# A change to a kernel

A Trainium2 kernel in raw Bass. Each change is traced through the code before it is run; then its result is given, and at the end why.

## The inputs

From the reference program:

~~~python
D_MODEL = 2048
BATCH = 1
SEQ = 256
DEPTH = 1
N_MIXERS = 2
HEAD_DIM = 128
GDN_QK_HEADS = D_MODEL // HEAD_DIM
GDN_V_HEADS = 2 * GDN_QK_HEADS
GDN_CONV = 4
GDN_CHUNK = 64
GDN_DQK = GDN_QK_HEADS * HEAD_DIM
GDN_DV = GDN_V_HEADS * HEAD_DIM
GDN_CONV_CH = 2 * GDN_DQK + GDN_DV
GDN_IN = GDN_CONV_CH + GDN_DV + 2 * GDN_V_HEADS
NSA_Q_HEADS = D_MODEL // HEAD_DIM
NSA_KV_HEADS = NSA_Q_HEADS // 4
NSA_GROUP = NSA_Q_HEADS // NSA_KV_HEADS
N_BRANCH = 3
CMP_LEN = 32
CMP_STRIDE = 16
SLC_LEN = 64
SLC_TOP = 16
WINDOW = 512
NSA_QBLOCK = 64
NSA_DQ = NSA_Q_HEADS * HEAD_DIM
NSA_DKV = NSA_KV_HEADS * HEAD_DIM
NSA_IN = NSA_DQ + 6 * NSA_DKV + NSA_Q_HEADS * N_BRANCH
_FF_RAW = -(-8 * D_MODEL // 3)
D_FF = -(-_FF_RAW // 256) * 256
ROPE_THETA = 10000.0
POS_OFFSET_MAX = 32768
LN_EPS = 1e-5
NORM_EPS = 1e-6
ALPHA_DN = (2 * DEPTH) ** 0.25
BETA_DN = (8 * DEPTH) ** -0.25
CHUNK = 64
CONV_WIDTH = D_MODEL
CONV_K = 3
SSM_WIDTH = D_MODEL // 2
SSM_GROUP = 16
SSM_STATE = 64
def setup_inputs(seed=0):
    out = dict(first_inputs(seed))
    for name, value in second_inputs(seed + 1).items():
        if name != "x":
            out[name + "_2"] = value
    return out
def setup_inputs(seed=0):
    import zlib
    import numpy as np
    out = dict(_drawn_inputs(seed))
    spreads = {}
    factors = {'mod_b': 4.884,
     'ln_b': 3.617,
     'gdn_norm_w': 3.353,
     'norm_g_2': 5.887,
     'a_re_2': 64.0,
     'a_im_2': 64.0,
     'log_dt_2': 64.0,
     'b_re_2': 64.0,
     'b_im_2': 64.0,
     'c_re_2': 64.0,
     'c_im_2': 64.0,
     'b_glu_2': 200.0,
     'final_g_2': 22.039,
     'd_skip_2': 4.817,
     'w_glu_2': 7.005,
     'w_out_b_2': 4.262}
    for name, (base, spread) in spreads.items():
        noise = np.random.default_rng([zlib.crc32(name.encode()), seed]).standard_normal(out[name].shape)
        drawn = base * np.exp(spread * noise) if base else spread * noise
        out[name] = __import__('jax').numpy.asarray(drawn.astype(out[name].dtype))
    for name, factor in factors.items():
        out[name] = (out[name] * factor).astype(out[name].dtype)
    return out
~~~

## The kernel

This version passes the check below. Parts that the changes do not touch are left out, as marked.

~~~python
import math
from contextlib import ExitStack
import concourse.bass as bass
import concourse.mybir as mybir
F32 = mybir.dt.float32
F32R = mybir.dt.float32r
ALU = mybir.AluOpType
ACT = mybir.ActivationFunctionType
P = 128
T = 256
TT = T // P
D = 2048
KD = D // P
NH = 32
NQK = 16
NIT = NQK // 2
# ... lines 17 to 24 left out
LEVELS = (2, 4, 8, 16, 32)
BIG = -1.0e30
V_MODB, V_C, V_FG = 0, 96, 112
# ... lines 28 to 33 left out
PEO = order("ssq", "rows", "gram", "ktok", "t2", "x2", "tx2", "u2", "x4", "tx4", "u4", "x8",
            "tx8", "u8", "x16", "tx16", "u16", "x32", "tx32", "u32", "x64", "ux64", "v0", "md0", "s", "o0", "r",
            "qs", "v1", "o1", "md1")
VO = order("qn", "qkn", "dt", "lt", "lm", "at", "tc", "uc", *[f"{a}{s}" for s in LEVELS for a in ("x", "t")],
           "x64", "u64", "md0", "o0", "rhs1", "o1", "oz", "md1", "on", "og")
AO = order("rnq", "rn", "exp", "kg", "vtok", "z", *[f"u{s}" for s in LEVELS], "v0", "s", "qs", "v1", "qkv", "rstd")
GO = order("rowm")
LN_QSCALE = -0.5 * math.log(128.0)
N_VEC = 12
NCH = 24
N_GDN = NCH * (NIT + 1)
RING = 3
# ... lines 46 to 51 stand in the diff
CK_HYB = CK_FD + 8
CK_MIX = CK_HYB + 32
CK_GA = CK_MIX + 128
# ... lines 55 to 60 left out
W_GDN = 128 * (NIT + 1)
# ... lines 62 to 66 left out
def chunk_of(g, n):
    return FIRST[n] if isinstance(g, int) and g == 0 else (n // 8, n % 8)
# ... lines 69 to 80 left out
def opening_order():
    def mods(a, b):
        return [("mod", t) for t in range(a, b)]
# ... lines 84 to 87 left out
    return [
        chunk(0) + mods(9, 11) + chunk(1) + mods(11, 12) + chunk(2) + cols(2) + chunk(3) + mods(12, 16)
        + chunk(4) + cols(3) + chunk(5) + mods(16, 18),
        chunk(6) + mods(18, 19) + chunk(7) + mods(19, 20) + chunk(8) + cols(4) + chunk(9) + mods(20, 24)
        + chunk(10) + cols(5) + chunk(11) + mods(24, 26),
        chunk(12) + mods(26, 28) + chunk(13) + cols(6) + chunk(14) + mods(28, 29) + chunk(15) + mods(29, 32) + cols(7)
# ... lines 94 to 96 left out
def loads_order():
    def beside(first, until, *at):
        return [x for t in range(first, until) for x in [("mod", t)] + [("chunk", n) for n, m in at if m == t]]
# ... lines 100 to 107 left out
def build(nc, A, out):
    ctx = ExitStack()
    with ctx:
        def sb(name, shape, dt=F32):
            return ctx.enter_context(nc.sbuf_tensor(name, shape, dt))
        def sem(name):
            return ctx.enter_context(nc.semaphore(name))
# ... lines 115 to 120 left out
        vc = sb("vc", [P, 640])
        cwv = vc[:, V_CW:V_CW + 256].rearrange("p (a t) -> p a t", a=4)
        identc = masks[:, 5, 0:64]
        pick2 = masks[0:2 * NH, 5, 64:64 + NH]
        modt = sb("modt", [P, 96])
        cst = sb("cst", [P, 4])
        sc1p = sb("sc1p", [P, KD])
        condt = sb("condt", [P, KD])
# ... lines 129 to 134 left out
        ARENA = 31900
        arena_at = nc.sbuf_base
        arena = sb("arena", [P, ARENA])
        at = [0]
        def take(*shape):
# ... lines 140 to 142 left out
            v = arena[:, at[0]:at[0] + n]
            at[0] += n
            assert at[0] <= ARENA, at
# ... lines 146 to 151 left out
        mw = [take(4, 512) for _ in range(2)]
        acc = take(2, 512)
        mod_at = [at[0] + 2048 * i for i in range(3)]
        pend = take(8, T)
# ... lines 156 to 161 stand in the diff
        Tb = take(8, P)
        Xc = Xb.rearrange("p a b -> p (a b)")[:, 0:512].rearrange("p (n t) -> p n t", t=64)
        Ub = take(8, P)
# ... lines 165 to 167 left out
        db_at = at[0]
        dTb = take(8, P)
        lTb = take(8, P)
        mod_at.append(at[0])
        aTb = take(8, P)
        vtok = take(8, P)
        kg_at = at[0]
        kg0 = take(VH, P)
        vn0 = take(VH, P)
        vn1, rhs1, ob, oz = kg0, vn0, dTb, lTb
# ... lines 178 to 184 left out
        ssq = take(8)
        rstd = take(8)
        sel = rstd[:, 0:1]
# ... lines 188 to 193 stand in the diff
        alog = take(4)
        def over(name, byte, *shape):
            return nc.alloc_sbuf_tensor_at(name, [P, *shape], F32R, offset=byte)
# ... lines 197 to 208 left out
        res = arena[:, A1:B1].rearrange("p (t n) -> p t n", t=TT)
        at[0] = 0
# ... lines 211 to 214 left out
        lnb_at = at[0]
        xs = arena[:, 0:TT * D].rearrange("p (t n) -> p t n", t=TT)
        assert TT * D == lnb_at
        g_row, b_row = take(D), take(D)
        assert at[0] == A1
        at[0] = B2
        sqo = arena[:, B1:B1 + 512]
        sqj = arena[:, lnb_at:lnb_at + 1024]
# ... lines 223 to 230 left out
        small_at = at[0]
# ... lines 232 to 238 left out
        at[0] = -(-at[0] // 8) * 8
        wx_at = at[0]
# ... lines 241 to 248 left out
        at[0] = 0
# ... lines 250 to 256 left out
        at[0] = B1
# ... lines 258 to 285 left out
        at[0] = 0
# ... lines 287 to 289 left out
        at[0] = gb_at
# ... lines 291 to 309 left out
        pg = [ctx.enter_context(nc.psum_tensor(f"pg{i}", [P, 1024], F32)) for i in range(2)]
        pd = [ctx.enter_context(nc.psum_tensor(f"pd{i}", [P, 1024], F32)) for i in range(2)]
# ... lines 312 to 323 left out
        s_mw = [sem(f"s_mw{i}") for i in range(2)]
# ... lines 325 to 337 left out
        s_acc = sem("s_acc")
        s_pe = sem("s_pe")
        s_v = sem("s_v")
# ... lines 341 to 360 left out
        s_fin = sem("s_fin")
        s_half = sem("s_half")
# ... lines 363 to 368 stand in the diff
        s_lc = sem("s_lc")
        s_ck = sem("s_ck")
# ... lines 371 to 379 left out
        s_ap = sem("s_ap")
# ... lines 381 to 420 left out
            def link(ins):
                n[0] += 1
                ins.then_inc(own, 1)
                eng.wait_ge(own, n[0])
# ... lines 425 to 429 left out
        mod_w = A["mod_w"][0].rearrange("(k p) n -> p k n", p=P)
# ... lines 431 to 440 left out
        def _(sp):
            def mod_load(t):
                if t >= 6:
                    sp.wait_ge(s_md, t - 5)
                k, ch = 4 * (t % 4), MOD_SEQ[t // 4]
                sp.dma_start(wm[t % 6], mod_w[:, k:k + 4, ch * 512:(ch + 1) * 512]).then_inc(s_mod[t % 6], 16)
            def gdn_load(g, c):
                sp.wait_ge(s_low, g * NCH + (c + 1))
                grp, kp = chunk_of(g, c)
                dst, k = wraw[c % 4], slice(2 * kp, 2 * kp + 2)
                if grp == 0:
                    sp.dma_start(dst[:, :, 0:256], w_in[:, k, bass.ds(g * 256 + GQ, 256)]).then_inc(s_w[c % 4], 16)
                    sp.dma_start(dst[:, :, 256:512], w_in[:, k, bass.ds(g * 256 + GK, 256)]).then_inc(s_w[c % 4], 16)
                else:
                    sp.dma_start(dst, w_in[:, k, bass.ds(g * 512 + (GV if grp == 1 else GZ), 512)]).then_inc(s_w[c % 4], 16)
# ... lines 456 to 468 left out
            for c in range(NCH):
                sp.wait_ge(s_low, NIT * NCH + (c + 1))
# ... lines 471 to 476 left out
            def load(j, per, c, src):
# ... lines 478 to 480 left out
                sp.dma_start(wraw[c % 4], src).then_inc(s_w[c % 4], 16)
            def loads(j, per, c, w, first, n, cols=0):
                for t in range(n):
                    src = w[:, 2 * t:2 * t + 2, first:]
                    load(j, per, c + t, src[:, :, bass.ds(cols, 512)])
# ... lines 486 to 525 left out
        def _(pool):
            link, restart = chain(pool, s_gg)
            def mod_load(base, t):
                pool.wait_ge(s_acc, base + (t - 1))
# ... lines 530 to 535 stand in the diff
                    .then_inc(s_low, 1)
            link(nc.gpsimd.memset(ident[:], 0.0))
            nc.gpsimd.affine_select(out=ident[:], in_=ident[:], compare_op=ALU.not_equal, fill=1.0, base=0,
# ... lines 539 to 547 left out
            nc.gpsimd.affine_select(out=mneg[:], in_=mneg[:], compare_op=ALU.is_ge, fill=BIG, base=0,
                                    pattern=[[1, P]], channel_multiplier=-1).then_inc(s_cst, 1)
            for s, m in [(1, m1t)] + list(msk.items()):
# ... lines 551 to 556 left out
                link(nc.gpsimd.affine_select(out=v, in_=v, compare_op=ALU.is_ge, fill=0.0, base=-lo,
                                             pattern=[[-2 * s, nb], [0, s]], channel_multiplier=1))
                nc.gpsimd.affine_select(out=v, in_=v, compare_op=ALU.is_ge, fill=0.0, base=hi,
                                        pattern=[[2 * s, nb], [0, s]], channel_multiplier=-1).then_inc(s_cst, 1)
            def batch(it, last=False):
                restart()
                rows = gcT[0:2 * NH, 0:P].unsqueeze(1).broadcast_to([2 * NH, VH, P])
                pick = pick2[:, bass.ds(it * VH, VH)].unsqueeze(2).broadcast_to([2 * NH, VH, P])
                nc.gpsimd.tensor_tensor(rowm[0:2 * NH], rows, pick, ALU.mult).then_inc(s_g, 1)
                for t in range(1, 22):
# ... lines 567 to 573 stand in the diff
                        low(it + 2, t)
                        if t < 2:
                            mod_load(it * 8 + 40, t)
# ... lines 577 to 584 left out
            for t in range(2):
                mod_load(32, t)
            with pool.Fori(0, NIT - 1) as j:
                batch(j)
# ... lines 589 to 594 stand in the diff
            with nc.allow_non_contiguous_dma("small parameters"):
                pool.dma_start(araw[0:PAIRS, 0, :], A["a_re_2"][0].rearrange("(r g) p -> r (g p)", g=2)).then_inc(s_raw, 16)
                pool.dma_start(araw[0:PAIRS, 1, :], A["a_im_2"][0].rearrange("(r g) p -> r (g p)", g=2)).then_inc(s_raw, 16)
# ... lines 598 to 603 stand in the diff
                            pool.dma_start(craw[c][q:q + 16, :, 64 * g:64 * g + 64],
                                           A[f"c_{nm}_2"][0].rearrange("(t i g) c p -> i g c t p", i=4, g=2)[i, g])\
                                .then_inc(s_craw[c], 16)
# ... lines 607 to 626 left out
            def row_load(dst, src, sem):
                pool.dma_start(dst, src.unsqueeze(0).broadcast_to([P, D])).then_inc(sem, 16)
# ... lines 629 to 660 left out
            nc.gpsimd.tensor_copy(arena[:, 0:2048], early).then_inc(s_pw, 1)
            pool.wait_ge(s_pw, 1)
            pool.wait_ge(s_ap, 7)
            pool.wait_ge(s_ut, 1)
            pool.sem_inc(s_tab, 1)
# ... lines 666 to 683 left out
        def _(pe):
            def tr(dst, src):
                n = src.shape[0]
                return nc.tensor.transpose(dst, src, ident[0:n, 0:n])
            pe.wait_ge(s_cst, 1)
            pe.wait_ge(s_c, 16)
            tr(pd[1][:, 0:KD], cstage).then_inc(s_p0, 1)
# ... lines 691 to 708 left out
            for t, n in enumerate(V_ROWS):
                dst = pd[0][:, 512 + t * P:512 + t * P + n] if t < 4 else pd[1][:, 512:512 + n]
# ... lines 711 to 732 left out
            pe.sem_inc(s_pk, RING)
            pe.sem_inc(s_ck, 4)
            def gchunk(g, c):
# ... lines 736 to 744 left out
                bank, first, last = pg[grp % 2], kp == 0, kp == 7
# ... lines 746 to 769 left out
            def ochunk(c):
                if c == 12:
                    pe.wait_ge(s_cd, NIT * 2)
                pe.wait_ge(s_low, NIT * NCH + (c + 5))
# ... lines 774 to 776 left out
                for h in range(TT):
                    if c == 0:
                        pe.wait_ge(s_zo, 2 * NIT - 1 + h)
# ... lines 780 to 816 left out
            def delta(it):
                bp, bv, ba, bg = it * len(PEO), it * len(VO), it * len(AO), it * len(GO)
                def V(name): pe.wait_ge(s_v, bv + VO[name])
                def Ac(name): pe.wait_ge(s_a, ba + AO0 + AO[name])
                pe.wait_ge(s_sq1, it + 1)
                if it:
                    pe.wait_ge(s_v, bv - len(VO) + VO["md1"])
# ... lines 824 to 828 left out
                m.then_inc(s_pe, 1)
# ... lines 830 to 836 left out
                m.then_inc(s_pe, 1)
                yield
                if it:
                    pe.wait_ge(s_v, bv)
# ... lines 841 to 847 left out
                m.then_inc(s_pe, 1)
# ... lines 849 to 853 left out
                m.then_inc(s_pe, 1)
# ... lines 855 to 876 left out
                m.then_inc(s_pe, 1)
                yield
                par = 1
                def x_step(s):
# ... lines 881 to 889 left out
                    m.then_inc(s_pe, 1)
# ... lines 891 to 894 left out
                for s in LEVELS:
# ... lines 896 to 906 left out
                    m.then_inc(s_pe, 1)
# ... lines 908 to 922 left out
                    t.then_inc(s_pe, 1)
# ... lines 924 to 933 left out
                m.then_inc(s_pe, 1)
# ... lines 935 to 937 left out
                def mod_flip(i):
                    pe.wait_ge(s_acc, it * 8 + 36 + 4 * i)
                    for q in range(4):
                        m = tr(pd[0][:, 512 + q * P:512 + (q + 1) * P], acc[:, i, q * P:(q + 1) * P])
                    m.then_inc(s_pe, 1)
                for h in range(VH):
                    m = nc.tensor.matmul(pd[0][:, h * P:(h + 1) * P], Ub[:, h, :], vtok[:, h, :], start=True, stop=True)
                m.then_inc(s_pe, 1)
                mod_flip(0)
# ... lines 947 to 950 left out
                m.then_inc(s_pe, 1)
                for h in range(VH):
                    m = nc.tensor.matmul(pd[1][:, 512 + h * P:512 + (h + 1) * P], aTb[:, h, :], vn0[:, h, :],
                                         start=True, stop=True)
                m.then_inc(s_pe, 1)
# ... lines 956 to 960 left out
                m.then_inc(s_pe, 1)
                V("md0")
# ... lines 963 to 965 left out
                m.then_inc(s_pe, 1)
# ... lines 967 to 971 left out
                m.then_inc(s_pe, 1)
                yield
                Ac("v1")
                Ac("qs")
                for h in range(VH):
# ... lines 977 to 983 stand in the diff
                    for h in range(VH):
                        m = tr(pdv(1)[:, c, h], oz[:, c * VH + h, :])
# ... lines 986 to 996 stand in the diff
                    project(c)
                    if c not in pause:
# ... lines 999 to 1001 left out
            for j in range(1, NIT - 1):
                steps = beside(delta(j), steps, lambda c: gchunk(j + 1, c))
            steps = beside(delta(NIT - 1), steps, ochunk)
            def chunk(j, per, c, bank, act, k0, first, last):
                pe.wait_ge(s_lc, j * per + (c + 5))
                s = c % 4
                for n in range(4):
                    for k in range(2):
                        for i, (w, x) in enumerate(((wh, 0), (wh, 1), (wl, 0))):
                            m = nc.tensor.matmul(bank[:, n * T:(n + 1) * T], w[s][:, k, n * P:(n + 1) * P],
                                                 act[x][:, k0 + k, :], skip_group_check=True,
                                                 start=(first and k == 0 and i == 0 and n % 2 == 0),
                                                 stop=(last and k == 1 and i == 2))
                m.then_inc(s_ck, 1)
            def tchunk(j, per, c, bank, act, k0, first, last, halfway=None):
                pe.wait_ge(s_lc, j * per + (c + 5))
                s = c % 4
                for h in range(TT):
                    for k in range(2):
                        for i, (x, w) in enumerate(((0, wh), (0, wl), (1, wh))):
                            m = nc.tensor.matmul(halves(bank)[:, h, :], act[x][:, k0 + k, h * P:(h + 1) * P],
                                                 w[s][:, k, :], skip_group_check=True,
                                                 start=(first and k == 0 and i == 0),
                                                 stop=(last and k == 1 and i == 2))
# ... lines 1026 to 1033 left out
            def row_of(bank, col):
                for k in range(8):
                    m = nc.tensor.matmul(bank[:, k * P:(k + 1) * P], modt[:, col + k:col + k + 1].broadcast_to([P, P]),
# ... lines 1037 to 1043 left out
            for t in range(CK_FF):
                g, k, last = out_chunk(t)
                if t < 8:
                    pe.wait_ge(s_os, k // 2 + 1)
                elif t == 8:
                    pe.wait_ge(s_ev, 1)
                elif t == 24:
                    pe.wait_ge(s_ev, 2)
                tchunk(0, 0, t, pg[g % 2], o_s, 2 * k, g >= 2 and k == 0, last, s_mid if t == CK_FF - 1 else None)
                if t == 0:
                    next(steps)
                if t == 2:
                    pe.wait_ge(s_v, NIT * len(VO))
# ... lines 1057 to 1059 left out
                if t == 15:
                    pe.wait_ge(s_ap, 1)
# ... lines 1062 to 1064 left out
                    for c in range(3):
                        m = tr(pd[0][:, c * PAIRS:(c + 1) * PAIRS], araw[0:PAIRS, c, :])
                    m.then_inc(s_pp, 1)
                    for c in range(8):
                        m = tr(pd[1][:, c * P:(c + 1) * P], craw[1][:, c, :])
                    m.then_inc(s_pp, 1)
                if t == 19:
                    pe.wait_ge(s_craw[0], 128)
                    pe.wait_ge(s_ap, 2)
# ... lines 1074 to 1079 stand in the diff
                    for i in range(2):
                        for c in range(8):
                            m = tr(pd[i][:, c * P:(c + 1) * P],
                                   bbar[i][:, 4 * c:4 * c + 4, :].rearrange("p a b -> p (a b)"))
                    m.then_inc(s_pp, 1)
            def flip(n, p, src, bank):
                pe.wait_ge(s_xn, 5 * n + p + 1)
                for k in range(*PIECES[p]):
                    for h in range(TT):
                        m = tr(bank[:, k % 4 * T + h * P:k % 4 * T + (h + 1) * P], src[:, h, k * P:(k + 1) * P])
                m.then_inc(s_tr, 1)
            pe.wait_ge(s_ap, 7)
# ... lines 1092 to 1096 left out
            pe.wait_ge(s_ap, 9)
            flip(0, 2, res, pd[1])
            def normed(n, t, src, bank):
                if t == 2:
                    flip(n, 3, src, bank)
                if t == 4:
                    pe.wait_ge(s_hx, 5 * n + 2)
                    flip(n, 4, src, pd[0])
# ... lines 1105 to 1114 left out
            def hidden_flip(it, bank):
                pe.wait_ge(s_hm, it + 1)
                for k in range(4):
                    for h in range(TT):
                        m = tr(bank[:, k * T + h * P:k * T + (h + 1) * P], halves(fl(hgt))[:, h, k * P:(k + 1) * P])
# ... lines 1120 to 1170 left out
            pe.sem_inc(s_yp, 8)
# ... lines 1172 to 1257 left out
        def _(act):
# ... lines 1259 to 1261 left out
            with nc.allow_non_contiguous_dma("small vectors"):
# ... lines 1263 to 1283 left out
                for dst, src in rows:
                    act.dma_start(dst, src).then_inc(s_vec, 16)
            nc.scalar.preload_act_table_set("silu_and_others")
            act.wait_ge(s_p0, 1)
            a(condt[:], pd[1][:, 0:KD], ACT.Silu).then_inc(s_a0, 1)
            act.wait_ge(s_p0, 2)
            a(vc[:, 0:512], pd[0][:, 512:1024], ACT.Copy).then_inc(s_a0, 1)
            a(vc[:, 512:V_DSK + 8], pd[1][:, 512:V_DSK + 8], ACT.Copy).then_inc(s_a0, 1)
            def mod_row(s):
                act.wait_ge(s_md, 4 * (s + 1))
                a(acc[:, s % 2, :], pd[0][:, 0:512], ACT.Copy).then_inc(s_mr, 1)
# ... lines 1295 to 1334 left out
            def gate_tokens():
                act.wait_ge(s_p0, 8)
                at = lambda t: pd[0][:, 512 + t * NH:512 + (t + 1) * NH]
                a(tk[:, 0:5, :].rearrange("p a b -> p (a b)"), pd[0][:, 512:512 + 5 * NH], ACT.Copy).then_inc(s_a0, 1)
                a(tk[:, 5, :], at(4), ACT.Copy, scale=-1.0).then_inc(s_a0, 1)
                a(tk[:, 6, :], at(5), ACT.Copy).then_inc(s_a0, 1)
# ... lines 1341 to 1357 left out
            def silu_qk(g):
                act.wait_ge(s_cd, g * 2 + 1)
                a(qk.rearrange("p a b -> p (a b)"), pend[:, 0:4, :].rearrange("p a b -> p (a b)"), ACT.Silu).then_inc(s_qk, 1)
            def silu_v(g):
                act.wait_ge(s_cd, g * 2 + 2)
                a(vT.rearrange("p a b -> p (a b)"), pend[:, 4:8, :].rearrange("p a b -> p (a b)"), ACT.Silu).then_inc(s_a, 1)
# ... lines 1364 to 1366 left out
            def delta(it, more):
                bp, bv = it * len(PEO), it * len(VO)
                def PEw(name): act.wait_ge(s_pe, bp + PEO[name])
                def V(name): act.wait_ge(s_v, bv + VO[name])
# ... lines 1371 to 1400 left out
                for s in LEVELS:
                    PEw(f"u{s}")
# ... lines 1403 to 1413 left out
                PEw("v0")
# ... lines 1415 to 1418 left out
                PEw("s")
                a(Sb.rearrange("p a b -> p (a b)"), pd[1][:, 0:512], ACT.Copy).then_inc(s_a, 1)
                yield
                PEw("qs")
# ... lines 1423 to 1428 left out
                PEw("v1")
# ... lines 1430 to 1435 left out
                else:
                    act.wait_ge(s_a, it * len(AO) + AO0 + AO["v1"])
                    act.sem_inc(s_a, 1)
# ... lines 1439 to 1441 left out
                    z_out(it + 1, 0)
                V("o1")
# ... lines 1444 to 1455 stand in the diff
            gh(0, 21)
            gate_decays()
# ... lines 1458 to 1469 left out
            silu_v(0)
            nc.scalar.preload_act_table_set("natural_log_exp_and_others")
# ... lines 1472 to 1479 stand in the diff
                        gh(j + 2, t - 22)
                    else:
                        act.wait_ge(s_pk, N_GDN + t - 21)
                        high(0, 0, t - 22)
                    if t == 8 and taps:
# ... lines 1485 to 1490 stand in the diff
                    pass
            def turn(j, more=None):
                if more:
                    more()
                gh(j + 2, 2)
# ... lines 1496 to 1499 left out
            def stream(j, per, c, n, events={}):
                for t in range(n):
                    if not (isinstance(j, int) and c + t + AHEAD >= CK_END):
# ... lines 1503 to 1507 left out
            def o_high(i):
                k = slice(4 * i, 4 * i + 4)
                a(fl(o_s[0][:, k, :]), fl(oT[:, k, :]), ACT.Copy).then_inc(s_oh, 1)
            with act.Fori(0, NIT - 2) as j:
# ... lines 1512 to 1518 stand in the diff
            act.wait_ge(s_v, (NIT - 1) * len(VO) + VO["og"])
            o_high(7)
            def ga1_out():
                act.wait_ge(s_pp, 1)
                a(ga1_row[:, 0:1024], pd[0][:], ACT.Copy, bias=1.0)
                a(ga1_row[:, 1024:D], pd[1][:], ACT.Copy, bias=1.0).then_inc(s_ap, 1)
            def prep0():
                act.wait_ge(s_pp, 2)
                a(fl(prm[:, 0:3, :]), pd[0][:, 0:3 * PAIRS], ACT.Copy).then_inc(s_ap, 1)
                act.wait_ge(s_pp, 3)
                a(BC[:, :, 3, :], pd[1][:].rearrange("p (t s) -> p t s", s=P), ACT.Copy, scale=-1.0).then_inc(s_ap, 1)
            def prep1():
                act.wait_ge(s_pp, 4)
                a(BC[:, :, 2, :], pd[0][:].rearrange("p (t s) -> p t s", s=P), ACT.Copy).then_inc(s_ap, 1)
            def prep2():
                act.wait_ge(s_vx, 2)
                a(prm[:, 8, :], prm[:, 7, :], ACT.Sin)
                a(prm[:, 9, :], prm[:, 7, :], ACT.Sin, scale=0.5).then_inc(s_ap, 1)
                nc.scalar.preload_act_table_set("natural_log_exp_and_others")
            def prep3():
                act.wait_ge(s_pp, 5)
                for c in range(2):
                    a(BC[:, :, c, :], pd[c][:].rearrange("p (t s) -> p t s", s=P), ACT.Copy).then_inc(s_ap, 1)
# ... lines 1542 to 1556 left out
            a(ga2_row[:, 0:1024], pg[0][:], ACT.Copy, bias=1.0).then_inc(s_ap, 1)
# ... lines 1558 to 1561 left out
            a(ga2_row[:, 1024:D], pd[1][:], ACT.Copy, bias=1.0).then_inc(s_ap, 1)
# ... lines 1563 to 1565 left out
            def gates(j, per, c, it):
                used(j, per, c)
                if not isinstance(it, int):
# ... lines 1569 to 1583 left out
            for sem in (s_za, s_gb):
                act.sem_inc(sem, 1)
# ... lines 1586 to 1658 left out
            def squares_o(g):
# ... lines 1660 to 1662 left out
                act.sem_inc(s_sq, 1)
# ... lines 1664 to 1681 left out
        def _(dve):
            v = nc.vector
            link, restart = chain(dve, s_vv)
            stt = v.scalar_tensor_tensor
            def mod_column(s):
                dve.wait_ge(s_cs, s + 1)
                i = 4 * MOD_SEQ[s]
                v.tensor_tensor(modt[:, i:i + 4], pd[0][:, 0:4], vc[:, V_MODB + i:V_MODB + i + 4], ALU.add)\
                    .then_inc(s_mc, 1)
            def hidden_first(c):
                dve.wait_ge(s_mc, 2 * c + 2)
                v.tensor_scalar(sc1p[:, 4 * c:4 * c + 4], modt[:, KD + 4 * c:KD + 4 * c + 4], 1.0, None, ALU.add)\
# ... lines 1694 to 1697 left out
                for k in range(4 * c, 4 * c + 4):
                    m = v.tensor_scalar(xT[:, k, :], xT[:, k, :], sc1p[:, k:k + 1], modt[:, k:k + 1], ALU.mult, ALU.add)
# ... lines 1700 to 1707 left out
                    .then_inc(s_low, 1)
            def mod_half(base, t, half):
                if half == 0:
# ... lines 1711 to 1721 stand in the diff
                if half == 1:
                    m.then_inc(s_acc, 1)
                    dve.wait_ge(s_acc, base + t + 1)
# ... lines 1725 to 1730 left out
            dve.sem_inc(s_low, 4)
            dve.sem_inc(s_acc, 32)
            dve.wait_ge(s_cst, 1)
            v.tensor_reduce(sel, ident[:].rearrange("p (a b) -> p a b", b=32)[:, :, 0], mybir.AxisListType.X, ALU.add)\
# ... lines 1735 to 1763 left out
            def conv(g, grp):
                for sh in range(1, 4):
                    if sh == 1:
                        dve.wait_ge(s_cv, g * 8 + 4 * grp + 4)
                    for n in range(4):
                        tile = grp * 4 + n
                        m = stt(out=pend[:, tile, sh:T], in0=pg[grp][:, n * T:(n + 1) * T - sh],
# ... lines 1771 to 1801 left out
            def delta(it, mods):
                bp, ba, bv = it * len(PEO), it * len(AO), it * len(VO)
                def PEw(name): dve.wait_ge(s_pe, bp + PEO[name])
                def Ac(name): dve.wait_ge(s_a, ba + AO0 + AO[name])
                def done(m): m.then_inc(s_v, 1)
# ... lines 1807 to 1827 left out
                dve.wait_ge(s_v, bv + VO["lt"])
# ... lines 1829 to 1833 left out
                for b in range(4):
                    m = v.tensor_tensor(aTb[:, 2 * b:2 * b + 2, :],
# ... lines 1836 to 1839 left out
                PEw("t2")
                done(v.tensor_tensor(heads(Tc), identc.unsqueeze(1).unsqueeze(1).broadcast_to([P, 4, 2, 64]),
                                     by_n(compact(pd[0])), ALU.subtract))
                dve.wait_ge(s_v, bv + VO["lm"])
# ... lines 1844 to 1846 left out
                for s in LEVELS:
                    PEw(f"x{s}")
# ... lines 1849 to 1852 left out
                    PEw(f"tx{s}")
# ... lines 1854 to 1857 left out
                PEw("x64")
                done(v.tensor_copy(Xc[:, 0:4, :].rearrange("p a b -> p (a b)"), pd[par][:, 0:256]))
                yield
                PEw("ux64")
                done(v.tensor_scalar(heads(Ub[0:64, :, 64:P]), by_n(compact(pd[1])[0:64]), -1.0, None, ALU.mult))
                yield
                PEw("md0")
                mod_sum(it, 0)
                PEw("o0")
                done(v.tensor_copy(ob[:, 0:VH, :].rearrange("p a b -> p (a b)"), pd[1][:, 512:1024]))
                yield
                PEw("r")
                for h in range(VH):
                    m = stt(out=rhs1[:, h, :], in0=pd[0][:, h * P:(h + 1) * P], scalar=tkc[:, 5, h:h + 1],
# ... lines 1872 to 1874 left out
                PEw("o1")
# ... lines 1876 to 1878 left out
                dve.wait_ge(s_v, bv + VO["o1"])
                Ac("z")
                done(v.tensor_tensor(oz, ob, zt, ALU.mult))
                if mods:
# ... lines 1883 to 1894 stand in the diff
                yield
            def mod_sum(it, i):
                v.tensor_reduce(modt[:, bass.ds(it * 8 + 32 + 4 * i, 4)],
                                pd[0][:, 512:1024].rearrange("p (q t) -> p q t", t=P), mybir.AxisListType.X,
                                ALU.add).then_inc(s_v, 1)
            def finish(it):
                dve.wait_ge(s_ot, it + 1)
                v.tensor_scalar(oT[:, bass.ds(it * VH, VH), :].rearrange("p h (c t) -> p c h t", c=TT),
                                pd[1][:].rearrange("p (c h t) -> p c h t", c=TT, h=VH), vc[:, V_NW:V_NW + 1], None,
                                ALU.mult).then_inc(s_v, 1)
            def o_low(i):
                dve.wait_ge(s_oh, i + 1)
                k = slice(4 * i, 4 * i + 4)
                v.tensor_tensor(fl(o_s[1][:, k, :]), fl(oT[:, k, :]), fl(o_s[0][:, k, :]).bitcast(F32),
                                ALU.subtract).then_inc(s_os, 1)
            def mods(base, t):
                for half in (0, 1) if t == 0 else (t,) if 2 <= t < 16 else ():
                    mod_half(base, half // 2, half % 2)
            def iteration(j):
                steps = delta(j, True)
                for t in range(18):
# ... lines 1916 to 1920 left out
                    if t == 13:
                        second = conv(j + 1, 1)
# ... lines 1923 to 1933 stand in the diff
                v.tensor_tensor(wl[c % 4][:], wraw[c % 4], wh[c % 4][:].bitcast(F32), ALU.subtract).then_inc(s_lc, 1)
            def stream(j, per, c, n, events={}):
                for t in range(n):
                    if not (isinstance(j, int) and c + t + AHEAD >= CK_END):
# ... lines 1938 to 1941 left out
                dve.wait_ge(s_ck, j * per + (c + 5))
            dve.sem_inc(s_lc, 4)
# ... lines 1944 to 1954 stand in the diff
            def factors():
                restart()
                lng, lnb = vc[:, V_LNG:V_LNG + KD], vc[:, V_LNB:V_LNB + KD]
                link(v.tensor_scalar(sc2p, modt[:, 4 * KD:5 * KD], 1.0, None, ALU.add))
                link(v.tensor_tensor(g1, lng, sc2p, ALU.mult))
                link(v.tensor_tensor(b1, lnb, sc2p, ALU.mult))
                link(v.tensor_tensor(b1, b1, modt[:, 3 * KD:4 * KD], ALU.add))
                ng = vc[:, V_NG:V_NG + KD]
                v.tensor_tensor(g2n, vc[:, V_LNG + KD:V_LNG + 2 * KD], ng, ALU.mult)
                link(v.tensor_tensor(b2n, vc[:, V_LNB + KD:V_LNB + 2 * KD], ng, ALU.mult))
# ... lines 1965 to 1975 left out
            def normalise(dst, p):
                k0, k1 = PIECES[p]
                cut = slice(P * k0, P * k1)
                for t in range(TT):
                    m = v.tensor_scalar(dst[:, t, cut], res[:, t, cut], mv[:, t, 0:1], rs[:, t:t + 1], ALU.subtract,
                                        ALU.mult)
                m.then_inc(s_xn, 1)
            def parts(dst, k, src):
                link(v.tensor_copy(fl(dst[0][:, k, :]), fl(src)))
                return v.tensor_tensor(fl(dst[1][:, k, :]), fl(src), fl(dst[0][:, k, :]).bitcast(F32), ALU.subtract)
# ... lines 1986 to 1997 left out
            def exp(o, x):
# ... lines 1999 to 2001 left out
                yield link(stt(out=tA, in0=tB, scalar=-LN2_HI, in1=tA, op0=ALU.mult, op1=ALU.add))
                yield link(stt(out=tA, in0=tB, scalar=-LN2_LO, in1=tA, op0=ALU.mult, op1=ALU.add))
                yield link(ts(tC, tA, 1.0 / math.factorial(8), None, ALU.mult))
                for n in range(7, 0, -1):
                    yield link(stt(out=tC, in0=tC, scalar=1.0 / math.factorial(n), in1=tA, op0=ALU.add, op1=ALU.mult))
                yield link(ts(tB, tB, 127.0, 0.0, ALU.add, ALU.max))
                yield link(ts(tint, tB, 8388608.0, None, ALU.mult))
                yield link(stt(out=o, in0=tC, scalar=1.0, in1=prm[:, 16, :], op0=ALU.add, op1=ALU.mult))
            def angles():
                dve.wait_ge(s_ap, 2)
# ... lines 2012 to 2017 left out
                yield link(stt(out=th, in0=tB, scalar=-TURN[0], in1=th, op0=ALU.mult, op1=ALU.add))
                yield link(stt(out=th, in0=tB, scalar=-TURN[1], in1=th, op0=ALU.mult, op1=ALU.add))
                yield link(stt(out=th, in0=tB, scalar=-TURN[2], in1=th, op0=ALU.mult, op1=ALU.add))
                ts(phi, th, 3.1415925, -3.1415925, ALU.min, ALU.max).then_inc(s_vx, 1)
            def inputs():
                dve.wait_ge(s_ap, 5)
                dve.wait_ge(s_braw, 64)
                yield link(stt(out=tD, in0=sh, scalar=-2.0, in1=sh, op0=ALU.mult, op1=ALU.mult))
                yield link(ts(cs, tD, 1.0, None, ALU.add))
                yield link(stt(out=tA, in0=rdec, scalar=-1.0, in1=cs, op0=ALU.add, op1=ALU.mult))
# ... lines 2028 to 2049 left out
                for _ in range(n):
                    next(gen, None)
            angle_steps, input_steps = angles(), inputs()
# ... lines 2053 to 2058 stand in the diff
                    advance(angle_steps, 7)
                elif t == 24:
                    advance(angle_steps, 1000)
                elif 25 <= t < 37:
                    advance(input_steps, 4)
                elif t == 37:
                    advance(input_steps, 1000)
                g, _, last = out_chunk(t)
                if last:
                    used(0, 0, t)
                    if g == 0:
                        dve.wait_ge(s_ap, 1)
# ... lines 2071 to 2073 left out
                    stt(out=part, in0=part, scalar=ALPHA, in1=halves(pg[g % 2]), op0=ALU.mult, op1=ALU.add)\
# ... lines 2075 to 2078 left out
            for t in range(TT):
# ... lines 2080 to 2085 left out
                stt(out=part, in0=part, scalar=ALPHA, in1=bank, op0=ALU.mult, op1=ALU.add).then_inc(s_ev, 1)
# ... lines 2087 to 2100 left out
            def carry(c):
# ... lines 2102 to 2105 left out
                link(stt(out=part, in0=part, scalar=ALPHA, in1=wide(g_row, c), op0=ALU.mult, op1=ALU.mult))
                link(stt(out=part, in0=wide(b_row, c), scalar=ALPHA, in1=part, op0=ALU.mult, op1=ALU.add))
# ... lines 2108 to 2127 left out
            dve.sem_inc(s_dn, 2)
            dve.wait_ge(s_ap, 9)
# ... lines 2130 to 2174 left out
            dve.sem_inc(s_h, 2)
            dve.sem_inc(s_yt, 2)
            for sem in (s_ya, s_m, s_ms):
                dve.sem_inc(sem, 1)
# ... lines 2179 to 2197 left out
            def pair(j, q):
# ... lines 2199 to 2201 left out
                turn = tabs[q % 2][:].unsqueeze(2).broadcast_to([P, 2, 2, T])
# ... lines 2203 to 2248 left out
            def taps(j, sh):
# ... lines 2250 to 2363 left out
~~~

## The check

Each version is built for the chip and then run in the instruction-level simulator with its race detector on. The run must end, and the outputs must be finite and agree with the reference within bounds. A version can fail by a data race, a semaphore race, a deadlock, NaN or inf, wrong values, a read of memory that it has not written, or a refusal by the build. The simulator fills memory that was never written with NaN and refuses most reads of bytes that still belong to an earlier tile.

## Change 1, to the kernel above

~~~diff
--- before.py
+++ after.py
@@ -46,6 +46,8 @@
 PAUSE = (3, 4, 23)
 PIECES = ((0, 2), (2, 4), (4, 8), (8, 12), (12, 16))
 FIRST_PAUSE = (1, 4, 23)
+LATE = NIT * 8 + 24
+LATE_AT = {2: 8, 3: 9, 5: 10, 6: 11, 9: 12, 10: 13, 13: 14, 14: 15}
 CK_FF = 40
 CK_FB = CK_FF + 16
 CK_FD = CK_FB + 24 * (KF // 4 - 1)
@@ -156,6 +158,7 @@
         zpend = take(VH, T)
         qk = take(4, T)
         vT = take(VH, T)
+        zxb = arena[:, at[0]:at[0] + 16 * P].rearrange("p (a b) -> p a b", b=P)
         zt = take(8, P)
         Xb = take(8, P)
         tb_at = at[0]
@@ -188,6 +191,8 @@
         bT = take(T)
         aT = take(T)
         wba = arena[:, kg_at:kg_at + 1024]
+        late = [x.rearrange("p a b -> p (a b)").rearrange("p (k n) -> p k n", n=512) for x in (pend, zxb)]
+        late_acc = aTb.rearrange("p a b -> p (a b)")[:, 0:512]
         wm = [arena[:, o:o + 2048].rearrange("p (k n) -> p k n", n=512) for o in mod_at] + mw
         gx = take(4, T)
         cstage = gx[0:KD, 0, 0:P]
@@ -363,6 +368,7 @@
         s_mid = sem("s_mid")
         s_pw = sem("s_pw")
         s_fg = sem("s_fg")
+        s_late = sem("s_late")
         s_fa = sem("s_fa")
         s_sg = sem("s_sg")
         s_hc = sem("s_hc")
@@ -530,6 +536,10 @@
                 k = t % 4
                 pool.dma_start(mw[t % 2], mod_w[:, 4 * k:4 * k + 4, bass.ds(base * 128 + (t // 4) * 512, 512)])\
                     .then_inc(s_mw[t % 2], 16)
+            def late_load(t):
+                pool.wait_ge(s_acc, LATE + (t - 1))
+                pool.dma_start(late[t % 2], mod_w[:, 4 * (t - 4):4 * (t - 4) + 4, LATE * 128 + 512:LATE * 128 + 1024])\
+                    .then_inc(s_mw[t % 2], 16)
             def low(g, c):
                 pool.wait_ge(s_hi, g * NCH + (c + 1))
                 nc.gpsimd.tensor_tensor(wl[c % RING][:], wraw[c % 4], wh[c % RING][:].bitcast(F32), ALU.subtract)\
@@ -567,7 +577,12 @@
                     if t == 5:
                         pool.wait_ge(s_v, it * len(VO) + VO["lm"])
                     low(it + 1, t + 2)
-                    if t >= 6 and t % 2 == 0 and t <= 16:
+                    if last:
+                        if t in (6, 10):
+                            mod_load(LATE, 2 + (t - 6) // 4)
+                        if t == 18:
+                            late_load(4)
+                    elif t >= 6 and t % 2 == 0 and t <= 16:
                         mod_load(it * 8 + 32, t // 2 - 1)
                 if not last:
                     for t in range(RING):
@@ -589,6 +604,7 @@
             batch(NIT - 1, True)
             restart()
             pool.wait_ge(s_v, NIT * len(VO))
+            late_load(5)
             pool.dma_start(res, A["x"][0].rearrange("(t p) n -> p t n", p=P)).then_inc(s_res, 16)
             for m in braw + craw:
                 link(nc.gpsimd.memset(m, 0.0))
@@ -598,6 +614,8 @@
                 pool.dma_start(ldraw[0:PAIRS, :], A["log_dt_2"][0].rearrange("(r g) -> r g", g=2)).then_inc(s_raw, 16)
                 for c, nm in ((1, "im"), (0, "re")):
                     for g in range(2):
+                        if g == 1:
+                            late_load(7 - c)
                         for i in range(4):
                             pool.wait_ge(s_ck, 4 + 8 * (1 - c) + 4 * g + i)
                             q = 32 * i + 16 * g
@@ -977,7 +995,10 @@
                     m = nc.tensor.matmul(pd[0][:, h * P:(h + 1) * P], aTb[:, VH + h, :], vn1[:, h, :],
                                          start=True, stop=True)
                 m.then_inc(s_pe, 1)
-                mod_flip(1)
+                if it < NIT - 1:
+                    mod_flip(1)
+                else:
+                    pe.sem_inc(s_pe, 1)
                 yield
                 V("on")
                 for c in range(TT):
@@ -986,11 +1007,8 @@
                 m.then_inc(s_ot, 1)
                 yield
             def beside(steps, before, project, pause=PAUSE):
-                if project is not ochunk:
-                    project(0)
+                project(0)
                 next(steps)
-                if project is ochunk:
-                    project(0)
                 if before:
                     next(before)
                 for c in range(1, NCH):
@@ -1074,6 +1092,12 @@
                     for c in range(8):
                         m = tr(pd[0][:, c * P:(c + 1) * P], craw[0][:, c, :])
                     m.then_inc(s_pp, 1)
+                if t == 22:
+                    pe.wait_ge(s_acc, LATE + 8)
+                    pe.wait_ge(s_ap, 4)
+                    for q in range(4):
+                        m = tr(pd[0][:, 512 + q * P:512 + (q + 1) * P], late_acc[:, q * P:(q + 1) * P])
+                    m.then_inc(s_late, 1)
                 if t == 38:
                     pe.wait_ge(s_vp, 1)
                     pe.wait_ge(s_ap, 4)
@@ -1444,12 +1468,11 @@
                 squares(VH, 2)
                 if more:
                     z_out(it + 1, 1)
-                if isinstance(it, int) and it == NIT - 2:
-                    o_high(0)
                 squares(VH + 2, 2)
                 link(a(rstd, ssq, ACT.Ln, scale=1.0 / P, bias=cst[:, 0:1]))
                 a(rstd, rstd, ACT.Exp, scale=-0.5).then_inc(s_a, 1)
                 yield
+            OUT_EARLY = {18: 0, 20: 1, 22: 2}
             STEP_AT = (1, 2, 3, 6, 7, 9, 11, 13, 15, 17, 19, 20, 21, 22, 23)
             act.wait_ge(s_v0, V0["cw"])
             gate_logs()
@@ -1472,8 +1495,8 @@
             def beside(j, taps=True):
                 steps = delta(j, taps)
                 for t in range(1, 24):
-                    if t < 6 and not taps:
-                        o_high(t + 1)
+                    if t < 5 and not taps:
+                        o_high(t + 2)
                     if t < 22:
                         gh(j + 1, t + 2)
                     elif taps:
@@ -1485,6 +1508,8 @@
                         tap(j + 1, 0)
                     if t == 16 and taps:
                         tap(j + 1, 1)
+                    if isinstance(j, int) and j == NIT - 2 and t in OUT_EARLY:
+                        o_high(OUT_EARLY[t])
                     if t in STEP_AT:
                         next(steps)
                 for _ in steps:
@@ -1512,7 +1537,7 @@
                 beside(j)
                 turn(j)
             beside(NIT - 2)
-            turn(NIT - 2, lambda: o_high(1))
+            turn(NIT - 2)
             beside(NIT - 1, False)
             act.wait_ge(s_pk, N_GDN + 3)
             high(0, 0, 2)
@@ -1711,11 +1736,13 @@
                     dve.wait_ge(s_mw[t % 2], base * 8 + (16 * (t // 2 + 1) - 8 * 32))
                 for k in range(2 * half, 2 * half + 2):
                     kk = (t % 4) * 4 + k
-                    dst = acc[:, (t // 4) % 2, :]
+                    behind = isinstance(base, int) and base == LATE and t >= 4
+                    dst = late_acc if behind else acc[:, (t // 4) % 2, :]
+                    src = (late if behind else mw)[t % 2][:, k, :]
                     if kk == 0:
-                        m = v.tensor_scalar(dst, mw[t % 2][:, k, :], condt[:, kk:kk + 1], None, ALU.mult)
+                        m = v.tensor_scalar(dst, src, condt[:, kk:kk + 1], None, ALU.mult)
                     else:
-                        m = stt(out=dst, in0=mw[t % 2][:, k, :], scalar=condt[:, kk:kk + 1], in1=dst,
+                        m = stt(out=dst, in0=src, scalar=condt[:, kk:kk + 1], in1=dst,
                                 op0=ALU.mult, op1=ALU.add)
                     if k < 3:
                         link(m)
@@ -1883,12 +1910,15 @@
                     squares(it + 1)
                 else:
                     low(0, 0, 0)
-                PEw("md1")
-                mod_sum(it, 1)
-                if not mods:
+                if mods:
+                    PEw("md1")
+                    mod_sum(it, 1)
+                else:
                     low(0, 0, 1)
+                    dve.wait_ge(s_v, bv + VO["oz"])
+                    dve.sem_inc(s_v, 1)
                 if isinstance(it, int) and it == NIT - 2:
-                    o_low(0)
+                    o_low(2)
                 dve.wait_ge(s_v, bv + VO["oz"])
                 Ac("rstd")
                 done(v.tensor_tensor(oz, oz, rstd.unsqueeze(2).broadcast_to([P, 8, P]), ALU.mult))
@@ -1923,11 +1953,13 @@
                     if 13 <= t < 16:
                         next(second)
                     mods(j * 8 + 32, t)
+                    if isinstance(j, int) and t == 16:
+                        o_low(0)
+                        o_low(1)
             with dve.Fori(0, NIT - 2) as j:
                 iteration(j)
                 finish(j)
             iteration(NIT - 2)
-            o_low(1)
             finish(NIT - 2)
             def low(j, per, c):
                 dve.wait_ge(s_hc, j * per + (c + 1))
@@ -1944,11 +1976,12 @@
             steps = delta(NIT - 1, False)
             for t in range(18):
                 next(steps, None)
-                if t < 5:
-                    o_low(t + 2)
-                mods(NIT * 8 + 24, t)
-            dve.wait_ge(s_v, (NIT - 1) * len(VO) + VO["md1"])
-            link(v.tensor_tensor(modt[:, 32:96], modt[:, 32:96], vc[:, V_MODB + 32:V_MODB + 96], ALU.add))
+                if t in (1, 3, 5, 7):
+                    o_low(3 + t // 2)
+                if t % 2 == 0 and t < 16:
+                    mod_half(LATE, t // 4, t // 2 % 2)
+            dve.wait_ge(s_v, (NIT - 1) * len(VO) + VO["md0"])
+            link(v.tensor_tensor(modt[:, 32:92], modt[:, 32:92], vc[:, V_MODB + 32:V_MODB + 92], ALU.add))
             finish(NIT - 1)
             low(0, 0, 2)
             o_low(7)
@@ -2053,6 +2086,13 @@
             def beside(t):
                 if t == 3:
                     factors()
+                if t in LATE_AT:
+                    mod_half(LATE, LATE_AT[t] // 2, LATE_AT[t] % 2)
+                if t == 24:
+                    dve.wait_ge(s_late, 1)
+                    link(v.tensor_reduce(modt[:, 92:96], pd[0][:, 512:1024].rearrange("p (q t) -> p q t", t=P),
+                                         mybir.AxisListType.X, ALU.add))
+                    link(v.tensor_tensor(modt[:, 92:96], modt[:, 92:96], vc[:, V_MODB + 92:V_MODB + 96], ALU.add))
                 if t == 13:
                     log_steps()
                 elif 16 <= t < 24:
~~~

### Trace

1. Hunks in order.
- Constants: `LATE = NIT*8+24 = 88`, `LATE_AT` maps stream trips to half-chunks 8..15.
- Arena: `zxb` names zt plus Xb (2048 words). `late = (pend, zxb)`, `late_acc` is the first 512 words of aTb. New semaphore `s_late`.
- Pool: new `late_load`. The last batch loads chunks 2 and 3 at t=6 and 10, and chunk 4 at t=18. Chunks 5, 6 and 7 load after the delta phase.
- PE: in the last delta, `mod_flip(1)` becomes `pe.sem_inc(s_pe, 1)`. `project(0)` comes first for ochunk too. New transposes run at t==22.
- ACT: o_high 0, 1, 2 move to trips 18, 20, 22 of `beside(NIT-2)`; 3..6 to trips 1..4 of the last.
- DVE: `mod_half` sources and destination; md1 in the last delta becomes a guarded `sem_inc`; o_low is moved; modt 92:96 finishes at t==24.

2. Chunk counts. `dve.sem_inc(s_acc, 32)` plus 8 per batch gives 88 at the last batch. Chunks 0 and 1 come from `mod_load(it * 8 + 40, t)` with it=6, base 88. Chunk 2 waits for 89, chunk 3 for 90, late_load 4..7 for 91..94. Each wait means the chunk two earlier on the same `s_mw` was consumed, so no two DMAs share one semaphore in flight. The DVE wait for chunk 4 is 88*8 + 48 - 256 = 496: seven batches of 64, then three loads. Consistent.

3. Does the slower DVE schedule hang? The last loop does halves at even t: chunk 0 ends at t=2, chunk 1 at 6, chunk 2 at 10, chunk 3 at 14. Pool t=6 needs 89 (DVE t=2); Pool t=10 needs 90 (DVE t=6). PE `mod_flip(0)` waits for 7*8+36 = 92, DVE t=14. DVE's own `PEw("md0")` step must then come after trip 14. The printed tail has at least two yields behind that step, and the loop has 18 trips, which fits a md0 step at trip 15 or 16. The exact yield count is in left-out lines. No cycle shows in print.

4. late buffers. `pend` is 8*256 = 2048 words and `zxb` 16*128 = 2048; each matches [4,512]. late_load(4) needs `s_acc` 91, which DVE posts in the last delta after waits on `s_a` values that come after `silu_v(7)`, the last reader of pend. late_load(5) follows `pool.wait_ge(s_v, NIT * len(VO))`, so zt and Xb are finished. `late_acc` is first written by DVE in the stream at t=2, after PE's last aTb read (`o1`). What res, braw, craw and bbar overlay stands in left-out lines, so no overlap can be shown.

5. Moved o_high. Do they overwrite something PE still reads? Where o_s lies is left out. If it covered the split activations, group i would cover kp 2i and 2i+1, read last by chunks 16+2i and 17+2i. At trip 18, `gh(j + 1, t + 2)` prepares chunk 20, and a ring of 3 requires chunk 17 done; trips 20 and 22 give 19 and 21. The schedule would be safe even then. oT groups 0..2 were finished iterations earlier. o_high(6) moves from trip 5 to trip 4, and the same ACT steps (1, 2, 3) precede both. Closed as far as print goes.

6. o_low order. Groups 0 and 1 run at t==16, group 2 inside delta before `on`, then 3..6 at t=1, 3, 5, 7, and 7 last. Counts are complete at eight. `s_os` counting needs group 2 after 0 and 1, so the `on` step must be trip 17; the 18-trip loop suggests that, the yields are left out. The wait for s_oh 3 needs ACT trip 22; `on` needs `Ac("rstd")` anyway, from ACT's last step. No deadlock is shown.

7. The replaced md1. PE's tail in the last delta is:
`m.then_inc(s_pe, 1)` on the `o1` matmuls, then `pe.sem_inc(s_pe, 1)`.
`PEO` places o1 immediately before md1. Who waits between? DVE has `PEw("o1")`, which is `s_pe >= bp + PEO["o1"]`, then combines pd[0]. Is the bare increment held until the matmul completes? The Trainium skill's PSUM page says a sequencer-only instruction waits only for prior instructions to be dispatched, so its increment can fire while the matmul is in flight.

8. Numbers for that. Let N be the value of `s_pe` after v1. The o1 matmul raises it to N+1 and the sem_inc to N+2. If the sem_inc lands first, `s_pe` is N+1 with o1 unfinished, and DVE's wait for o1 is met by the wrong increment; with several matmuls still queued the skew could even satisfy an earlier wait such as v1. No own-semaphore wait stands between the two PE lines. The same kernel guards this elsewhere: ACT does `act.wait_ge(s_a, ... AO["v1"])` before `act.sem_inc(s_a, 1)`, and this diff's DVE replacement does `dve.wait_ge(s_v, bv + VO["oz"])` before `dve.sem_inc(s_v, 1)`. The PE line has no such guard, so one wait can be met by different increments.

9. Does a later wait hide it? V("on") comes after the yield, behind the sem_inc, and DVE consumes o1 directly after its own wait. Nothing else orders DVE with o1. The suspicion stands.

10. project(0) first: ochunk(0) waits for s_low, s_os and s_zo, all produced during iteration 6, so it does not depend on delta(7). Closed.

11. Late transposes. At t==22 PE waits for s_acc 96 (chunk 7, DVE trip 14) and s_ap 4 (the copy of pd[0]), then writes pd[0] columns 512..1023. DVE at t==24 waits for s_late, and `link` orders its two writes of modt 92:96. late_load(6) follows s_ck up to 7 and is read at trip 9; late_load(7) follows s_ck up to 15, PE chunk 11, and is read at trip 13. Columns 32:92 get their bias earlier, after md0. No cycle is seen.

12. Weighing. The overlay questions are open but not shown as faults. The unguarded PE increment is visible in print and stands in every schedule as an unordered increment of a semaphore with a live waiter. The forecast is a semaphore race on `s_pe` in the last delta, with the DVE read of pd[0] as its consequence.

Verdict before the run: it fails with a semaphore race (chance of passing: 30 in 100).

### Result

The version failed with a semaphore race.

~~~text
SemaphoreRace: DVE (I-19226) waits for semaphore $139 s_pe >= 247, which can be met by PE (I-9879) (incremented it to 245), PE (I-9897) (incremented it to 246), PE (I-9916) (incremented it to 247) and also by PE (I-9879) (incremented it to 245), PE (I-9897) (incremented it to 246), PE (I-9917) (incremented it to 248): on hardware the wait may pass after either.
~~~

## Trying a fix

Steps 7 and 8 found it. With `bp` = 7·31 = 217, DVE's `PEw("o1")` needs 247; I-9916 is the o1 matmul and I-9917, giving 248, the bare `pe.sem_inc(s_pe, 1)`. A repair must order that increment after o1's, as the two guarded replacements do.

~~~diff
--- before.py
+++ after.py
@@ -999,4 +999,5 @@
                     mod_flip(1)
                 else:
+                    pe.wait_ge(s_pe, bp + PEO["o1"])
                     pe.sem_inc(s_pe, 1)
                 yield
~~~

PE now holds its bare increment until `s_pe` reaches 247, so 248 is ordered after every increment that DVE's o1 wait counts. The wait rests only on matmuls already issued and adds no deadlock; no count changes. What remains is a second fault that this one hid: the overlays of `zxb` and `pend`, and the place of the step with `o_low(2)`, depend on left-out lines. That keeps the chance moderate. Chance of passing: 70 in 100.

The patched version passed the check.

The run confirms that one wait on PE's own semaphore removes the race, and that no second fault behind it fails the check; the patched version was not run on a chip. The words before the run that "What remains is a second fault that this one hid" named a risk, and no such fault appeared. Nor must a repair order the increment after o1's: an increment ordered after DVE's wait for 247 would be safe too. It cures the fault and keeps the whole change. It gives up one overlap: PE issues nothing behind the o1 matmuls of the last delta until they complete. The doubts over overlays and the `o_low(2)` step, left open by left-out lines, brought no failure.

## Why change 1 failed

The deciding rule is the Trainium skill's PSUM page: an increment on a sequencer-only instruction can fire while the matmul is in flight, and an engine-attached update fires on completion.

Before the change, `mod_flip(1)` raised the count on its last transpose, an engine instruction that completes in program order after o1. By that page a chip could be harmed (not run): DVE could use the result before it is written, or collide with the write in PSUM. The o1 matmuls' write to `pd[0]` is printed; DVE's read of it stands in left-out lines behind `PEw("o1")` and is inferred.

The trace in hindsight. Steps 7 and 8 decided it.

One aside in step 8 is false: "the skew could even satisfy an earlier wait such as v1". PE runs `Ac("v1")` before the o1 matmuls, and ACT runs `PEw("v1")` ahead of its v1 work (likely what raises that count, in left-out lines), so 246 is already reached. Only the wait for 247 is exposed.

The other numbers recount correctly: 496, 92, 91 to 94, 96. The "PE chunk 11" of step 11 holds only as the eleventh chunk, t = 10: `s_ck` starts at 4 and chunk t brings it to t + 5.

Steps 3 and 6 rested on uncounted yields, and steps 4 and 5 on unseen overlays. The patched version keeps those lines and passed, which settles these doubts for the simulator only. The trace itself claimed no second fault.

To carry over. When a dropped engine instruction's semaphore count is replaced by a bare `sem_inc`, check every wait on that semaphore that the bare increment could meet early. The increment is safe if it is ordered after that wait, or after the increments that the wait counts, for instance by a wait of the engine on its own semaphore. A count that rides on a later engine instruction, which completes after the earlier one, is ordered too.
